# A change to a kernel

A Trainium2 kernel in raw Bass. Each change is traced through the code before it is run; then its result is given, and at the end why.

## The inputs

From the reference program:

~~~python
D_MODEL = 1024
BATCH = 1
SEQ = 512
DEPTH = 2
ROPE_THETA = 10000.0
QBLOCK = 128
NORM_EPS = 1e-6
NEG_INF = -1e30
MLA_HEADS = 8
MLA_Q_LORA = 384
MLA_KV_LORA = 256
MLA_NOPE = 64
MLA_ROPE = 32
MLA_V = 64
SWA_HEADS = 8
SWA_KV_HEADS = 2
SWA_HD = 64
SWA_WINDOW = 128
DIFF_HEADS = 4
DIFF_HD = 64
FOX_HEADS = 8
FOX_HD = 64
FORGET_BIAS_MEAN = 3.0
EVEN_WIDTH = MLA_HEADS * MLA_V + SWA_HEADS * SWA_HD
ODD_WIDTH = DIFF_HEADS * 2 * DIFF_HD + FOX_HEADS * FOX_HD
EVEN_SPLITS = [MLA_Q_LORA, MLA_KV_LORA, MLA_ROPE, SWA_HEADS * SWA_HD,
               SWA_KV_HEADS * SWA_HD, SWA_KV_HEADS * SWA_HD, EVEN_WIDTH]
ODD_SPLITS = [DIFF_HEADS * 2 * DIFF_HD, DIFF_HEADS * 2 * DIFF_HD, DIFF_HEADS * 2 * DIFF_HD,
              FOX_HEADS * FOX_HD, FOX_HEADS * FOX_HD, FOX_HEADS * FOX_HD, FOX_HEADS, ODD_WIDTH]
EVEN_IN = sum(EVEN_SPLITS)
ODD_IN = sum(ODD_SPLITS)
N_MIXERS = 2
CONV_WIDTH = 31
HGRN_HEADS = 8
HGRN_DK = D_MODEL // HGRN_HEADS
CHUNK = 64
D_FF = 4 * D_MODEL
def setup_inputs(seed=0):
    out = dict(first_inputs(seed))
    for name, value in second_inputs(seed + 1).items():
        if name != "x":
            out[name + "_2"] = value
    return out
def setup_inputs(seed=0):
    import zlib
    import numpy as np
    out = dict(_drawn_inputs(seed))
    spreads = {}
    factors = {'b_ada': 2.865,
     'g_pre': 4.902,
     'g_post': 6.233,
     'ev_q_norm': 8.0,
     'ev_kv_norm': 8.0,
     'ev_sinks': 8.0,
     'od_subln': 34.402,
     'norm1_g_2': 4.009,
     'ada_b_2': 2.728,
     'conv_dw_b_2': 21.962,
     'conv_ln_g_2': 5.139,
     'conv_ln_b_2': 43.147,
     'hgrn_lb_logits_2': 8.0,
     'hgrn_gn_g_2': 6.204,
     'norm2_g_2': 4.842}
    for name, (base, spread) in spreads.items():
        noise = np.random.default_rng([zlib.crc32(name.encode()), seed]).standard_normal(out[name].shape)
        drawn = base * np.exp(spread * noise) if base else spread * noise
        out[name] = __import__('jax').numpy.asarray(drawn.astype(out[name].dtype))
    for name, factor in factors.items():
        out[name] = (out[name] * factor).astype(out[name].dtype)
    return out
~~~

## The kernel

This version passes the check below. Parts that the changes do not touch are left out, as marked.

~~~python
import numpy as np
import concourse.bass as bass
from concourse import mybir
from contextlib import ExitStack
F32, F32R, BF16, U8 = mybir.dt.float32, mybir.dt.float32r, mybir.dt.bfloat16, mybir.dt.uint8
ALU, ACT, AX = mybir.AluOpType, mybir.ActivationFunctionType, mybir.AxisListType
P, S, D = 128, 512, 1024
C = D // P
NT = S // P
RING = 4
RAW_RING = 3
# ... lines 12 to 18 stand in the diff
TAPS = 31
# ... lines 20 to 22 left out
    at, where = 0, {}
# ... lines 24 to 27 left out
VECTORS, NV = columns([
# ... lines 29 to 32 left out
TABLES, NTAB = columns([("ident", P), ("ones", P), ("perm64", P), ("perm96", P), ("causal", P),
# ... lines 34 to 38 left out
        at, n = TABLES[name]
# ... lines 40 to 53 left out
    for name, dim, rows in (("64", 64, np.arange(P)), ("96", 32, np.arange(64, 96))):
# ... lines 55 to 80 left out
        at, n = VECTORS[name]
# ... lines 82 to 99 left out
def weight_tiles(I):
# ... lines 101 to 107 left out
    for rows in (slice(512, 1024), slice(0, 512)):
# ... lines 109 to 128 left out
    for n, t in enumerate(out):
# ... lines 130 to 136 stand in the diff
    return np.ascontiguousarray(np.broadcast_to(np.stack([I["c"][0], I["c_2"][0]])[None], (P, 2, D)))
N_TILES = 20 + 16 + 16 + 33 + 8 + 24 + 64 + 48 + 64
N_ADA = 144
PARTITION_END = 229344
class Signal:
    def __init__(self, sem):
        self.sem, self.total = sem, 0
    def take(self, n):
        m = Mark(self.sem, self.total)
        self.total += n
        return m
class Mark:
    def __init__(self, sem, base):
        self.sem, self.base = sem, base
    def at(self, k, less=0):
        return k + (self.base - less)
def build(nc, x_in, vec_in, tab_in, mask_in, w_in, ada_in, cond_in, out, upto=99):
    ctx = ExitStack()
    with ctx:
        sems = {}
        free_places = {"a_split": 2, "glu": 2}
        def signal(name):
            if name not in sems:
                sems[name] = Signal(ctx.enter_context(nc.semaphore(name)))
                sems[name].total = free_places.get(name, 0)
            return sems[name]
        def sb(name, shape, dt=F32):
            return ctx.enter_context(nc.sbuf_tensor(name, shape, dt))
        XT = sb("xT", [P, C, S])
        hh_at = (nc.sbuf_base + 31) // 32 * 32
        hl_at = hh_at + 4 * C * S
        HH, HL = sb("h_hi", [P, C, S], F32R), sb("h_lo", [P, C, S], F32R)
        assert nc.sbuf_base == hl_at + 4 * C * S
        RAW = sb("w_raw", [P, RAW_RING, D])
        WH, WL = sb("w_hi", [P, RING, D], F32R), sb("w_lo", [P, RING, D], F32R)
        ADA = sb("ada_raw", [P, ADA_RING, D])
        VEC, TAB = sb("vectors", [P, NV]), sb("tables", [P, NTAB])
        MASKS = sb("level_masks", [P, 2, len(LEVELS), P], U8)
        MOD, MODRAW = sb("mod", [P, N_ADA]), sb("mod_sums", [P, N_ADA])
        COND = sb("cond", [P, D])
        GAIN = sb("gains", [P, 64])
# ... lines 178 to 183 left out
        def view(kb, shape, size=None):
            n = int(np.prod(shape))
            a = AR[:, int(kb * 256):int(kb * 256) + n]
            if len(shape) == 1:
                return a
            names = "abcd"[:len(shape)]
            return a.rearrange(f"p ({' '.join(names)}) -> p {' '.join(names)}", **{names[i]: shape[i] for i in range(len(shape))})
        def place_at(name, offset, shape, dt=F32):
            return nc.alloc_sbuf_tensor_at(name, shape, dt, offset=offset)
        bank = [ctx.enter_context(nc.psum_tensor(f"bank{i}", [P, S], F32)) for i in range(8)]
        def vec(name, i=0, n=1):
            at, _ = VECTORS[name]
            return VEC[:, at + i:at + i + n]
        def tab(name, rows=slice(0, P), c0=0, n=None):
# ... lines 198 to 201 left out
        arrived = [ctx.enter_context(nc.semaphore(f"w_arrived{i}")) for i in range(RAW_RING)]
# ... lines 203 to 211 stand in the diff
        out_sent = ctx.enter_context(nc.semaphore("out_sent"))
        class Own:
            def __init__(self, name):
                self.sem, self.n = ctx.enter_context(nc.semaphore(name)), 0
# ... lines 216 to 219 left out
        def split_hi(eng, n):
            slot, raw, w = n % RING, n % RAW_RING, tile_width[n]
# ... lines 222 to 231 stand in the diff
        tile_width = []
        bank_read = {}
        def free_bank(pe, mark):
            if mark:
                pe.wait_ge(*mark)
        ada_given = [ADA_FIRST]
        def ada_next(tiles):
            places = {}
            for t in tiles:
                if ada_given[0] < N_ADA:
                    places[t] = (ada_given[0],)
                    ada_given[0] += 1
            return places
        class Stage:
# ... lines 246 to 248 left out
            def dve(self, e): pass
            def pool(self, e): pass
            def pe_step(self, e, i): self.pe(e)
            def act_step(self, e, i): self.act(e)
# ... lines 253 to 260 stand in the diff
                next_tile[0] += count
                tile_width.extend([K * M] * count)
                if isinstance(chunks, Mark):
                    chunks = [after(chunks, k) for k in range(K)]
# ... lines 265 to 271 left out
            def matmuls(self, t, ks):
                slot, o = (self.n0 + t) % RING, bank[self.banks[t]][0:self.M, :]
                for k in ks:
                    cols = slice(k * self.M, (k + 1) * self.M)
                    nc.tensor.matmul(o, WH[:, slot, cols], self.hi(k), start=(k == 0), stop=False)
# ... lines 277 to 291 stand in the diff
                        pe.wait_ge(self.chunks[k].sem, self.chunks[k].at(1))
                    last = self.matmuls(t, (k,))
                if p == self.parts - 1:
                    last.then_inc(tile_done, 1)
            def evacuate(self, eng, t):
# ... lines 297 to 303 stand in the diff
                    if self.parts == 1:
                        self.evacuate(act, t)
# ... lines 306 to 312 stand in the diff
                    t = t - 1 if p == 1 or t == self.count else -1
# ... lines 314 to 321 left out
        class Interleaved(Project):
# ... lines 323 to 329 stand in the diff
                    last.then_inc(tile_done, 1)
# ... lines 331 to 336 left out
        def plain_evac(dst, at, func=ACT.Copy, rows=slice(0, P)):
            place = dst if callable(dst) else lambda k: dst[:, k, :]
            def evac(eng, b, t, j, half, free):
                nc.scalar.activation(place(t + at)[rows, :], b[rows, :], func).then_inc(free.sem, 1)
# ... lines 341 to 358 stand in the diff
            slot = place % ADA_RING
            if a == 48:
                dve.wait_ge(cond_ready.sem, cond_ready.at(2))
            dve.wait_ge(ada_arrived[slot], 16 * (place // ADA_RING + 1))
            nc.vector.tensor_tensor_reduce(ADA[:, slot, :], ADA[:, slot, :], COND[:], 1.0, 0.0, ALU.mult, ALU.add,
                                           MODRAW[:, a:a + 1]).then_inc(ada_summed, 1)
        class ModBias(Stage):
            def __init__(self, first, end):
                self.first, self.end, self.read = first, end, signal("mod_ready").take(1)
            def dve(self, dve):
                dve.wait_ge(ada_summed, self.end)
                n = self.end - self.first
                nc.vector.tensor_tensor(MOD[:, self.first:self.end], MODRAW[:, self.first:self.end], vec("b_ada0", self.first, n), ALU.add).then_inc(self.read.sem, 1)
                dve.wait_ge(self.read.sem, self.read.at(1))
        def norm_scratch(kb):
            return view(kb, (2, S)), view(kb + 4, (2, S)), view(kb + 8, (2, S)), view(kb + 12, (S,)), view(kb + 14, (S,))
        class Norm(Stage):
# ... lines 376 to 437 left out
            def dve_step(self, dve, i):
# ... lines 439 to 472 left out
                if k >= 1:
# ... lines 474 to 476 left out
                    if self.func or not self.bias:
                        h = self.h if self.func else self.t
                        nc.vector.tensor_tensor(lo, h[:, j % 2, :], hi.bitcast(F32), ALU.subtract).then_inc(self.split.sem, 1)
                    else:
                        nc.vector.scalar_tensor_tensor(lo, self.t[:, j % 2, :], self.bias(j), hi.bitcast(F32), ALU.add, ALU.subtract).then_inc(self.split.sem, 1)
        schedule = []
        def run(s):
            for i in range(s.steps):
# ... lines 485 to 492 stand in the diff
                if self._act: self._act(e)
            def dve(self, e):
                if self._dve: self._dve(e)
        cond_ready = signal("cond_ready").take(2)
        consts_ready = signal("consts_ready").take(4)
# ... lines 498 to 520 stand in the diff
        class Tokens(Stage):
            def __init__(self, items, ready=(), banks=(6, 7)):
# ... lines 523 to 585 left out
            def __init__(self, items, on="pool"):
                self.items, self.on, self.steps = items, on, len(items)
                self.copied = signal("keys_copied_" + on).take(len(items))
# ... lines 589 to 757 left out
            def __init__(self, place):
                self.place = place
            def take(self, dve, g, read):
                nc.vector.tensor_copy(self.place(g), bank[7][:]).then_inc(read.sem, 1)
        class Gated:
            def __init__(self, n, gates, tmp, hi, lo, gated):
                self.gates, self.tmp, self.hi, self.lo, self.gated = gates, tmp, hi, lo, gated
                self.done = signal("out_split").take(n)
            def take(self, dve, g, read):
                dve.wait_ge(self.gated.sem, self.gated.at(g + 1))
                if g:
                    dve.wait_ge(self.done.sem, self.done.at(g))
                nc.vector.scalar_tensor_tensor(self.tmp[:], bank[7][:], 0.5, self.gates(g), ALU.mult, ALU.mult).then_inc(read.sem, 1)
                dve.wait_ge(read.sem, read.at(g + 1))
# ... lines 772 to 775 left out
        def weave(*tracks):
            order = []
            for n, (stage, start, every, *span) in enumerate(tracks):
                first, end = span or (0, stage.steps)
                order += [(start + every * (i - first), n, i, stage) for i in range(first, end)]
            for _, _, i, stage in sorted(order, key=lambda o: o[:3]):
                schedule.append((stage, i))
        def gate_gain(l):
            ready = signal("gains").take(1)
            def dve(d):
                nc.vector.tensor_tensor(GAIN[:, 8:16], MOD[:, 24 * l + 16:24 * l + 24], vec("g_post", 8 * l, 8), ALU.mult).then_inc(ready.sem, 1)
                d.wait_ge(ready.sem, ready.at(1))
# ... lines 788 to 791 left out
            def dve(d):
                nc.vector.scalar_tensor_tensor(GAIN[:, 0:8], MOD[:, at + 8:at + 16], 1.0, vec("g_pre", 8 * l, 8), ALU.add, ALU.mult).then_inc(ready.sem, 1)
                d.wait_ge(ready.sem, ready.at(1))
# ... lines 795 to 797 left out
        class GateProject(Project):
            def __init__(self, count, K, M, hi, lo, place, **more):
                self.place, self.turned_on = place, signal("gate_tanh").take(count)
                Project.__init__(self, count, K, M, hi, lo, [], self.times, evac_engine="dve", **more)
            def times(self, dve, b, t, j, half, free):
                dve.wait_ge(self.turned_on.sem, self.turned_on.at(t + 1))
                nc.vector.scalar_tensor_tensor(self.place(t), self.place(t), 1.0, b[:], ALU.add, ALU.mult).then_inc(free.sem, 1)
            def act_step(self, act, i):
                Project.act_step(self, act, i)
                t, p = i // self.parts, i % self.parts
                if t and (p == 1 or t == self.count):
# ... lines 809 to 821 stand in the diff
                      ready=[(after(a1.free, 3), 2)], sums=7)
            tv = Tokens([(Z[:, SV, :], 0, P, VS, after(a1.free, SV))], banks=(6,))
            whole = slice(0, P)
# ... lines 825 to 831 stand in the diff
            swa_out = Gated(4, lambda g: G[:, 4 + g, :], tmp, lambda g: SH[:, g, :], lambda g: SL[:, g, :], gates.free)
            swa = Attention([([(Z[64 * (h % 2):64 * (h % 2) + 64, SQ + h // 2, :], Z[64 * (h % 2):64 * (h % 2) + 64, SV - h // 4, :])],
# ... lines 834 to 840 stand in the diff
            low = slice(64, 96)
            r1 = Rope([(Z[low, KR, :], low, None)] + [(Q[low, h, :], low, after(pq.free, h)) for h in range(8)], "perm96", "cos96", "sin96",
# ... lines 843 to 849 left out
            mla_out = Gated(4, lambda g: G[:, g, :], tmp, lambda g: HH[:, g, :], lambda g: HL[:, g, :], after(gates.free, 4))
            mla = Attention([([(Q[0:96, h, :], KV[0:96, h, :])], (lambda j, h=h: VM[:, j, h, :])) for h in range(8)], 96.0 ** -0.5,
                            mla_out, E, PT, ready=[(swa_out.done, 4)], made={h: (after(r1.roped, h + 1), after(spread.copied, h)) for h in range(8)})
# ... lines 853 to 861 stand in the diff
            return (np0.t_ready, C)
        xready = even_layer()
        class HeadNorm(Stage):
            def __init__(self, items, gates, hi, lo, scale, sq, tmp, sums, ready, gated, free):
# ... lines 866 to 924 left out
        class Split(Stage):
            def __init__(self, src, n, hi, lo, ready):
                self.src, self.n, self.hi, self.lo, self.ready = src, n, hi, lo, ready
                self.high, self.split = signal("o_hi").take(n), signal("o_split").take(n)
# ... lines 929 to 933 left out
            def dve(self, dve):
                for k in range(self.n):
                    dve.wait_ge(self.high.sem, self.high.at(k + 1))
                    nc.vector.tensor_tensor(self.lo[:, k, :], self.src[:, k, :], self.hi[:, k, :].bitcast(F32), ALU.subtract).then_inc(self.split.sem, 1)
        final, final_src = xready, XT[:]
        lam_init = 0.8 - 0.6 * float(np.exp(-0.3))
        def odd_layer(xready):
            mod_gain(1)
            n1 = run(Norm(XT, C, lambda k: GAIN[:, k:k + 1], lambda k: MOD[:, 24 + k:25 + k], HH, HL, 0, ready=[xready]))
# ... lines 943 to 949 stand in the diff
            u, mn, NF, products = Z[0:8, FF, :], view(4, (S,))[0:8, :], view(82, (S,))[0:8, :], view(6, (2, 64))
# ... lines 951 to 958 left out
                step(1, nc.vector.tensor_scalar(u, u, vec("forget")[0:8, :], None, ALU.add))
# ... lines 960 to 971 left out
            def forget_act(a):
# ... lines 973 to 976 left out
                a.wait_ge(fg.sem, fg.at(6))
# ... lines 978 to 984 stand in the diff
                             ready=[(fg, 11), (r1.roped, 8), (tv.copied, 4)], lam=lamcol, dv=P)
            a2 = Project(12, C, P, HH, HL, [], plain_evac(Z, FQ), ada=ada_next(range(12)), banks=(0, 1, 2), parts=4)
# ... lines 987 to 995 left out
                            made={2 * g: (after(a2.free, g), after(a2.free, 4 + g), after(tf.copied, g)) for g in range(4)})
# ... lines 997 to 1002 stand in the diff
            ol = lambda k: HL[:, k, :] if k < 4 else FL[:, k - 4, :]
            yp = run(Project(8, C, P, oh, ol, [(hn.split, 4)], plain_evac(Y, 0), chunks=[None] * 4 + [after(fox_out.done, k) for k in range(4)], ada=ada_next(range(8))))
# ... lines 1005 to 1018 stand in the diff
                g = MOD[:, bass.ds(t + gate_at, 1)]
                nc.vector.scalar_tensor_tensor(x, b[:], g, x, ALU.mult, ALU.add).then_inc(free.sem, 1)
# ... lines 1021 to 1026 stand in the diff
                squared, a_hi, a_split = signal("a_squared").take(8), signal("a_hi").take(8), signal("a_split").take(8)
                relued = signal("relued").take(8)
                def evac(eng, b, t, j, half, free, squared=squared, a_split=a_split, relued=relued):
                    eng.wait_ge(a_split.sem, a_split.at(t, less=1))
                    nc.scalar.activation(R2[:, j % 2, :], b[:], ACT.Relu).then_inc(free.sem, 1)
                    eng.wait_ge(free.sem, free.at(t, less=-1))
                    nc.scalar.activation(A2[:, j % 2, :], R2[:, j % 2, :], ACT.Square).then_inc(squared.sem, 1)
                def work(eng, t, j, half, squared=squared, a_hi=a_hi, a_split=a_split):
                    eng.wait_ge(squared.sem, squared.at(t, less=-1))
                    nc.vector.tensor_copy(AH[:, bass.ds(t, 1), :].rearrange("p a s -> p (a s)"), A2[:, j % 2, :]).then_inc(a_hi.sem, 1)
# ... lines 1037 to 1052 stand in the diff
            padded = signal("u_padded").take(2)
# ... lines 1054 to 1066 left out
            def conv_work(eng, t, j, half):
# ... lines 1068 to 1074 left out
                eng.wait_ge(glu.sem, glu.at(c, less=-1))
                at, _ = VECTORS["dw_w"]
                bat, _ = VECTORS["dw_b"]
                nc.vector.tensor_scalar(y, u[:, 0:S], VEC[:, bass.ds(c * TAPS + at, 1)], VEC[:, bass.ds(c + bat, 1)], ALU.mult, ALU.add).then_inc(taps.sem, 1)
                for tap in range(1, TAPS):
# ... lines 1080 to 1089 stand in the diff
                self.h, self.buf, self.projected, self.woven = h, buf, projected, woven
                self.gated, self.mixed, self.logged = signal("gate_sigmoid").take(2), signal("gate_mixed").take(2), signal("gate_logged").take(2)
                self.kmul = signal("k_scaled").take(2)
            def act(self, act):
                B, K, Q, GF = (self.buf[k] for k in "B K Q GF".split())
# ... lines 1095 to 1114 left out
                    nc.vector.tensor_scalar(self.buf["K"][:, d, :], self.buf["K"][:, d, :], om, None, ALU.mult).then_inc(self.kmul.sem, 1)
# ... lines 1116 to 1120 left out
            def __init__(self, head, SQ, R, T):
                self.head, self.SQ, self.R, self.T = head, SQ, R, T
                self.squared, self.summed, self.rooted, self.applied = (signal(k).take(1) for k in ("o_squared", "o_square_summed", "o_square_read", "o_applied"))
                self.scaled = signal("o_rstd").take(1)
# ... lines 1125 to 1139 left out
        class HgrnHead(Stage):
# ... lines 1141 to 1222 left out
            def dve(self, dve):
                def order3(a, c):
                    return a.rearrange("p (b c) -> p b c", c=c)
                for d in range(2):
                    B = self.B[:, d, :]
# ... lines 1228 to 1292 left out
        def lower_bounds():
# ... lines 1294 to 1316 left out
                nc.scalar.activation(STAT[:, 64:80], STAT[:, 64:80], ACT.Exp).then_inc(s2.sem, 1)
# ... lines 1318 to 1324 stand in the diff
                          E2=view(43, (S,)), AX=view(45, (6 * P,)), VT=view(48, (NT, P)), OS=view(50, (S,)), ET=STAT[:, 90:94])
            T, SQ, R = view(52, (S,)), view(54, (S,)), view(56, (S,))
            OH = view(60, (8, S))
            def head_buffers(h):
                at = 14 * (h % 2)
                return dict(shared, Q=view(at, (S,)), K=view(at + 2, (2, S)), B=view(at + 6, (2, S)), VF=view(at + 10, (S,)), GF=view(at + 12, (S,)))
            def head_evac(buf):
                places = [buf["Q"], buf["B"][:, 0, :], buf["B"][:, 1, :], buf["VF"], buf["GF"]]
# ... lines 1333 to 1339 stand in the diff
                gates = run(Gates(h, buf, pj.free, woven))
# ... lines 1341 to 1347 left out
                tv = run(Tokens([(buf["VF"], 0, P, buf["VT"], None)], ready=ready, banks=(6,)))
                woven = Interleaved(5, C, P, HH, HL, [], head_evac(head_buffers(h + 1))) if h < 7 else None
                head = run(HgrnHead(h, buf, gates, tv, last_norm, woven))
                pj = woven
            run(Do(dve=head.add_directions))
            norm = run(HgrnNorm(head, SQ, R, T))
# ... lines 1354 to 1360 stand in the diff
        if upto >= 3:
# ... lines 1362 to 1374 left out
        @block.sync
# ... lines 1376 to 1382 stand in the diff
                slot = place % ADA_RING
                if place >= ADA_RING:
# ... lines 1385 to 1395 stand in the diff
            assert order == list(range(ADA_FIRST, N_ADA))
# ... lines 1397 to 1403 stand in the diff
                    sp.dma_start(COND[:], cond_in[:, 1, :]).then_inc(cond_in_sbuf, 16)
                if a is not None and a + ADA_RING < N_ADA:
                    modulation(a + ADA_RING)
            sp.wait_ge(final[0].sem, final[0].at(final[1]))
            sp.dma_start(out.rearrange("(c p) s -> p c s", p=P), final_src).then_inc(out_sent, 16)
            sp.wait_ge(out_sent, 16)
        @block.tensor
        def _(pe):
            pe.sem_inc(tile_done, RING)
            for name, places in free_places.items():
                if name in sems:
                    pe.sem_inc(sems[name].sem, places)
# ... lines 1416 to 1418 left out
        def _(act):
            for s, i in schedule:
# ... lines 1421 to 1427 stand in the diff
        def _(pool):
# ... lines 1429 to 1433 left out
    I = {k: np.ascontiguousarray(v) for k, v in inputs.items()}
# ... lines 1435 to 1450 left out
~~~

## The check

Each version is built for the chip and then run in the instruction-level simulator with its race detector on. The run must end, and the outputs must be finite and agree with the reference within bounds. A version can fail by a data race, a semaphore race, a deadlock, NaN or inf, wrong values, a read of memory that it has not written, or a refusal by the build. The simulator fills memory that was never written with NaN and refuses most reads of bytes that still belong to an earlier tile. The race detector takes semaphore waits and drains, with what follows from them, as order. Queue order serves between TensorE's matmuls and transposes, except in the row-tile case below; on another engine it does not order a compute instruction's write after an earlier compute instruction's read, whatever the distance. It also counts as data races, when nothing orders them, two engines on one PSUM bank and 32-partition quadrant, reads included; two matmuls from different row tiles of one tiling mode into one bank and quadrant; and two Pool instructions in which different Q7 cores both read or both write the same 16 partitions, the cores being counted from each operand's start partition. A wait on an engine's compute instruction covers its earlier compute instructions. Most reads of SBUF or PSUM bytes last written under another tensor's name are refused, padding included.

## Change 1, to the kernel above

~~~diff
--- before.py
+++ after.py
@@ -12,7 +12,6 @@
 AHEAD = RING - 1
 ADA_RING = 2
 ADA_FIRST = 16
-MOD_LATE = 89
 EPS = 1e-6
 MASKED = -1e30
 LEVELS = (64, 32, 16, 8, 4, 2, 1)
@@ -130,7 +129,8 @@
         full[n, :, :t.shape[1]] = t
     return full
 def ada_tiles(I):
-    out = [I["w_ada"][l][:, 128 * j:128 * j + 128].T for l in (0, 1) for j in range(24)]
+    first = [j for k in range(C) for j in (k, C + k)] + list(range(2 * C, 24))
+    out = [I["w_ada"][l][:, 128 * j:128 * j + 128].T for l in (0, 1) for j in (first if l == 0 else range(24))]
     out += [I["ada_w_2"][l][:, 128 * j:128 * j + 128].T for l in (0, 1) for j in range(48)]
     return np.ascontiguousarray(np.stack(out))
 def cond_rows(I):
@@ -203,9 +203,12 @@
         ada_arrived = [ctx.enter_context(nc.semaphore(f"ada_arrived{i}")) for i in range(ADA_RING)]
         first_ada = [ctx.enter_context(nc.semaphore(f"first_ada{i}")) for i in range(ADA_FIRST // 2)]
         cond_in_sbuf = ctx.enter_context(nc.semaphore("cond_in_sbuf"))
+        x_here = Mark(ctx.enter_context(nc.semaphore("x_here")), 0)
+        ones_here = Mark(ctx.enter_context(nc.semaphore("ones_here")), 0)
         vectors_in = ctx.enter_context(nc.semaphore("vectors_in"))
         inputs_in = ctx.enter_context(nc.semaphore("inputs_in"))
         w_hi_ready = ctx.enter_context(nc.semaphore("w_hi_ready"))
+        first_lo_ready = ctx.enter_context(nc.semaphore("first_lo_ready"))
         w_lo_ready = ctx.enter_context(nc.semaphore("w_lo_ready"))
         tile_done = ctx.enter_context(nc.semaphore("tile_done"))
         ada_summed = ctx.enter_context(nc.semaphore("ada_summed"))
@@ -222,10 +225,12 @@
             eng.wait_ge(arrived[raw], 16 * (n // RAW_RING) + 16)
             eng.wait_ge(tile_done, n + 1)
             nc.scalar.activation(WH[:, slot, 0:w], RAW[:, raw, 0:w], ACT.Copy).then_inc(w_hi_ready, 1)
+        def lower_half(n):
+            return (first_lo_ready, n + 1) if n < AHEAD else (w_lo_ready, n - AHEAD + 1)
         def split_lo(eng, n):
             slot, raw, w = n % RING, n % RAW_RING, tile_width[n]
             eng.wait_ge(w_hi_ready, n + 1)
-            nc.vector.tensor_tensor(WL[:, slot, 0:w], RAW[:, raw, 0:w], WH[:, slot, 0:w].bitcast(F32), ALU.subtract).then_inc(w_lo_ready, 1)
+            eng.tensor_tensor(WL[:, slot, 0:w], RAW[:, raw, 0:w], WH[:, slot, 0:w].bitcast(F32), ALU.subtract).then_inc(lower_half(n)[0], 1)
         def after(mark, k):
             return Mark(mark.sem, mark.base + k)
         next_tile = [0]
@@ -253,8 +258,9 @@
             def dve_step(self, e, i): self.dve(e)
             def pool_step(self, e, i): self.pool(e)
         class Project(Stage):
-            def __init__(self, count, K, M, hi, lo, ready, evac, evac_engine="act", dve_work=None, chunks=None, ada=None, banks=(0, 1, 2, 3), parts=1):
-                self.ada, self.parts, self.steps = ada or {}, parts, count * parts + (1 if parts > 1 else 0)
+            def __init__(self, count, K, M, hi, lo, ready, evac, evac_engine="act", dve_work=None, chunks=None, ada=None, banks=(0, 1, 2, 3), parts=1, outer=1):
+                self.ada, self.parts, self.outer = ada or {}, parts, outer
+                self.steps = count * parts + (1 if parts > 1 else 0) - (outer - 1)
                 self.n0, self.count, self.K, self.M = next_tile[0], count, K, M
                 self.hi = hi if callable(hi) else lambda k: hi[:, k, :]
                 self.lo = lo if callable(lo) else lambda k: lo[:, k, :]
@@ -277,15 +283,32 @@
                     nc.tensor.matmul(o, WH[:, slot, cols], self.lo(k), start=False, stop=False)
                     last = nc.tensor.matmul(o, WL[:, slot, cols], self.hi(k), start=False, stop=(k == self.K - 1))
                 return last
+            def place_of(self, i):
+                t, p = i // self.parts, i % self.parts
+                return (t + self.outer - 1 if i else 0), p
+            def first_tiles(self, pe):
+                for k in range(self.K):
+                    for t in range(self.outer):
+                        if k == 0:
+                            pe.wait_ge(*lower_half(self.n0 + t))
+                            free_bank(pe, self.before[t])
+                        if t == 0 and self.chunks[k]:
+                            pe.wait_ge(self.chunks[k].sem, self.chunks[k].at(1))
+                        last = self.matmuls(t, (k,))
+                        if k == self.K - 1:
+                            last.then_inc(tile_done, 1)
             def pe_step(self, pe, i):
-                t, p = i // self.parts, i % self.parts
+                t, p = self.place_of(i)
                 if t == self.count:
                     return
                 if i == 0:
                     for m, k in self.ready:
                         pe.wait_ge(m.sem, m.at(k))
+                    if self.outer > 1:
+                        self.first_tiles(pe)
+                        return
                 if p == 0:
-                    pe.wait_ge(w_lo_ready, self.n0 + t + 1 + RING)
+                    pe.wait_ge(*lower_half(self.n0 + t))
                     free_bank(pe, self.before[t])
                 for k in range(p * self.K // self.parts, (p + 1) * self.K // self.parts):
                     if self.chunks and t == 0 and self.chunks[k]:
@@ -297,7 +320,10 @@
                 eng.wait_ge(tile_done, self.n0 + t + 1 + RING)
                 self.evac(eng, bank[self.banks[t]], t, t % RING, t // 2, self.free)
             def act_step(self, act, i):
-                t, p = i // self.parts, i % self.parts
+                t, p = self.place_of(i)
+                for t in range(self.outer) if i == 0 else (t,):
+                    self.act_tile(act, t, p)
+            def act_tile(self, act, t, p):
                 if t < self.count and p == 0 and self.n0 + t + AHEAD < N_TILES:
                     split_hi(act, self.n0 + t + AHEAD)
                 if self.who == "act":
@@ -306,7 +332,10 @@
                     elif t and (p == 1 or t == self.count):
                         self.evacuate(act, t - 1)
             def dve_step(self, dve, i):
-                t, p = i // self.parts, i % self.parts
+                t, p = self.place_of(i)
+                for t in range(self.outer) if i == 0 else (t,):
+                    self.dve_tile(dve, t, p)
+            def dve_tile(self, dve, t, p):
                 if t < self.count and p == min(1, self.parts - 1) and self.n0 + t + AHEAD < N_TILES:
                     split_lo(dve, self.n0 + t + AHEAD)
                 if self.parts > 1:
@@ -323,7 +352,7 @@
             def pe_part(self, pe, t, part):
                 n = self.n0 + t
                 if part == 0:
-                    pe.wait_ge(w_lo_ready, n + 1 + RING)
+                    pe.wait_ge(*lower_half(n))
                     free_bank(pe, self.before[t])
                 last = self.matmuls(t, range(part * self.K // 4, (part + 1) * self.K // 4))
                 if part == 3:
@@ -341,18 +370,23 @@
             return evac
         class FirstAda(Stage):
             def __init__(self):
-                self.read = signal("mod_ready").take(1)
-            def dve(self, dve):
-                dve.wait_ge(cond_ready.sem, cond_ready.at(1))
-                dve.wait_ge(vectors_in, 16)
-                for t in range(ADA_FIRST):
-                    if t % 2 == 0:
-                        dve.wait_ge(first_ada[t // 2], 16)
+                self.steps = C
+                self.read = signal("mod_ready").take(C)
+                self.gained = signal("gains").take(C)
+            def dve_step(self, dve, k):
+                if k == 0:
+                    dve.wait_ge(cond_ready.sem, cond_ready.at(1))
+                    dve.wait_ge(vectors_in, 16)
+                dve.wait_ge(first_ada[k], 16)
+                for part in range(2):
+                    t, to = 2 * k + part, C * part + k
                     nc.vector.tensor_tensor_reduce(first_tiles[:, t, :], first_tiles[:, t, :], COND[:], 1.0, 0.0, ALU.mult, ALU.add,
-                                                   MODRAW[:, t:t + 1]).then_inc(ada_summed, 1)
-                dve.wait_ge(ada_summed, ADA_FIRST)
-                nc.vector.tensor_tensor(MOD[:, 0:ADA_FIRST], MODRAW[:, 0:ADA_FIRST], vec("b_ada0", 0, ADA_FIRST), ALU.add).then_inc(self.read.sem, 1)
-                dve.wait_ge(self.read.sem, self.read.at(1))
+                                                   MODRAW[:, to:to + 1]).then_inc(ada_summed, 1)
+                dve.wait_ge(ada_summed, 2 * k + 2)
+                nc.vector.tensor_tensor(MOD[:, k:C + k + 1:C], MODRAW[:, k:C + k + 1:C], vec("b_ada0", k, C + 1)[:, ::C], ALU.add).then_inc(self.read.sem, 1)
+                dve.wait_ge(self.read.sem, self.read.at(k + 1))
+                nc.vector.tensor_scalar(GAIN[:, k:k + 1], MOD[:, C + k:C + k + 1], 1.0, vec("g_pre", k), ALU.add, ALU.mult).then_inc(self.gained.sem, 1)
+                dve.wait_ge(self.gained.sem, self.gained.at(k + 1))
         first_tiles = view(0, (ADA_FIRST, D))
         def ada_tile(dve, a):
             place = a - ADA_FIRST
@@ -485,8 +519,10 @@
                 schedule.append((s, i))
             return s
         class Do(Stage):
-            def __init__(self, pe=None, act=None, dve=None):
-                self._pe, self._act, self._dve = pe, act, dve
+            def __init__(self, pe=None, act=None, dve=None, pool=None):
+                self._pe, self._act, self._dve, self._pool = pe, act, dve, pool
+            def pool(self, e):
+                if self._pool: self._pool(e)
             def pe(self, e):
                 if self._pe: self._pe(e)
             def act(self, e):
@@ -498,23 +534,21 @@
         def setup_act(act):
             act.wait_ge(cond_in_sbuf, 16)
             nc.scalar.activation(COND[:], COND[:], ACT.Silu).then_inc(cond_ready.sem, 1)
-            act.wait_ge(vectors_in, 16)
-            act.wait_ge(inputs_in, 48)
+        def first_hi(act):
             for n in range(AHEAD):
                 split_hi(act, n)
+        def first_lo(pool):
+            for n in range(AHEAD):
+                split_lo(pool, n)
         def setup_dve(dve):
-            dve.wait_ge(vectors_in, 16)
-            dve.wait_ge(inputs_in, 48)
+            dve.wait_ge(inputs_in, 32)
             for i, name in enumerate(("ident", "causal", "before")):
                 nc.vector.tensor_copy(BM[:, i, :], tab(name)).then_inc(consts_ready.sem, 1)
             nc.vector.tensor_copy(MASKS[:].rearrange("p a b c -> p (a b c)"), view(64, (2 * len(LEVELS) * P,))).then_inc(consts_ready.sem, 1)
-            for n in range(AHEAD):
-                split_lo(dve, n)
         def constants_pe(pe):
-            pe.wait_ge(inputs_in, 48)
+            pe.wait_ge(inputs_in, 32)
             pe.wait_ge(consts_ready.sem, consts_ready.at(4))
-        run(FirstAda())
-        run(Do(None, setup_act, setup_dve))
+        run(Do(None, setup_act))
         def second_cond_act(act):
             act.wait_ge(cond_in_sbuf, 32)
             nc.scalar.activation(COND[:], COND[:], ACT.Silu).then_inc(cond_ready.sem, 1)
@@ -809,13 +843,13 @@
                     act.wait_ge(tile_done, self.n0 + t + RING)
                     nc.scalar.activation(self.place(t - 1), bank[self.banks[t - 1]][:], ACT.Tanh, scale=0.5).then_inc(self.turned_on.sem, 1)
         def even_layer():
-            run(Do(pe=constants_pe))
-            mod_gain(0)
-            n1 = run(Norm(XT, C, lambda k: GAIN[:, k:k + 1], lambda k: MOD[:, k:k + 1], HH, HL, 0))
+            n1 = Norm(XT, C, lambda k: GAIN[:, k:k + 1], lambda k: MOD[:, k:k + 1], HH, HL, 0,
+                      scratch=(view(72, (2, S)), view(76, (2, S)), None, view(80, (S,)), None), ready=[(x_here, 16), (ones_here, 16)])
+            weave((n1, -1, 0.1, 0, C), (FirstAda(), 0, 1), (n1, 1.5, 1, C, C + 1), (Do(act=first_hi, pool=first_lo), 1.6, 1), (n1, 2.6, 0.75, C + 1, 2 * C + 2))
             G, Q, KV, Z = view(0, (8, S)), view(16, (8, S)), view(32, (8, S)), view(48, (12, S))
             VM, VS, tmp = view(72, (NT, 8, 64)), view(80, (NT, P)), view(82, (S,))
             KR, SK, SV, SQ = 5, 6, 7, 8
-            a1 = Project(12, C, P, HH, HL, [], plain_evac(Z, 0), chunks=n1.split, ada=ada_next(range(12)))
+            a1 = Project(12, C, P, HH, HL, [], plain_evac(Z, 0), chunks=n1.split, ada=ada_next(range(12)), outer=3)
             nq = Norm(Z[:, 0:3, :], 3, lambda k: vec("q_norm", k), None, HH, HL, 0, scratch=(view(16, (2, S)), view(20, (2, S)), None, view(28, (S,)), None),
                       ready=[(a1.free, 3)], sums=6)
             nk = Norm(Z[:, 3:5, :], 2, lambda k: vec("kv_norm", k), None, HH, HL, 4, scratch=(view(24, (2, S)), view(72, (2, S)), None, view(30, (S,)), None),
@@ -825,7 +859,7 @@
             r2 = Rope([(Z[:, z, :], whole, after(a1.free, z)) for z in (SK, SQ, SQ + 1, SQ + 2, SQ + 3)], "perm64", "cos64", "sin64", view(44, (S,)), view(46, (S,)))
             keys = Copies([(Z[0:64, SV, :], Z[0:64, SK, :], (r2.roped, tv.copied)), (Z[64:128, SV, :], Z[0:64, SK, :], ()),
                            (Z[0:64, SK, :], Z[64:128, SK, :], ())], on="dve")
-            weave((a1, 0, 1), (nq, 3.2, 1, 0, 4), (nk, 6.4, 1, 0, 3), (r2, 7.3, 1, 0, 1), (tv, 8.4, 1), (keys, 8.5, 0.1), (r2, 9.3, 1, 1, 5))
+            weave((a1, 2, 1), (Do(constants_pe, None, setup_dve), 3.1, 1), (nq, 3.2, 1, 0, 4), (nk, 6.4, 1, 0, 3), (r2, 7.3, 1, 0, 1), (tv, 8.4, 1), (keys, 8.5, 0.1), (r2, 9.3, 1, 1, 5))
             SH, SL = place_at("swa_hi", arena_offset + 8 * 1024, [P, 4, S], F32R), place_at("swa_lo", arena_offset + 64 * 1024, [P, 4, S], F32R)
             late = lambda r: view(32 + 2 * r, (S,))
             gates = GateProject(8, C, P, HH, HL, lambda t: G[:, (t + 4) % 8, :], parts=4, ada=ada_next(range(8)))
@@ -834,7 +868,7 @@
                               (lambda j, h=h: VS[:, j, 64 * (h // 4):64 * (h // 4) + 64])) for h in range(8)], 64.0 ** -0.5,
                             swa_out, [late(r) for r in range(4)], [late(4), late(5)], ready=[(keys.copied, 3)], window=True, sink=True,
                             made={2 * g: (after(r2.roped, 1 + g),) for g in range(4)})
-            pq = Project(8, 3, 96, HH, HL, [(nq.split, 3)], plain_evac(Q, 0, rows=slice(0, 96)))
+            pq = Project(8, 3, 96, HH, HL, [(nq.split, 3)], plain_evac(Q, 0, rows=slice(0, 96)), ada=ada_next(range(0, 8, 2)))
             weave((swa, 0, 1), (gates, 0.3, 0.6), (nq, 20.4, 0.5, 4, 8), (nk, 22.4, 0.5, 3, 6), (pq, 24.6, 1))
             E, PT = [view(48 + 2 * r, (S,)) for r in range(4)], [view(56, (S,)), view(80, (S,))]
             pk = Project(8, 2, P, HH[:, 4:6, :], HL[:, 4:6, :], [(nk.split, 2)], plain_evac(KV, 0), banks=(0, 1))
@@ -853,9 +887,8 @@
             weave((mla, 0, 1), (pk, -5, 2), (r1, -3.8, 0.8, 0, 2), (tm, -3.5, 4), (spread, -2.2, 4), (r1, 1.2, 4, 2, 9), (y1, 11.3, 1.4))
             def add(eng, b, t, j, half, free):
                 nc.vector.tensor_tensor(Y(t), b[:], Y(t), ALU.add).then_inc(free.sem, 1)
-            y2 = run(Project(8, 4, P, HH, HL, [], add, evac_engine="dve", chunks=mla_out.done, ada=ada_next(range(8))))
-            run(ModBias(16, 48))
-            run(Do(act=second_cond_act))
+            y2 = run(Project(8, 4, P, HH, HL, [], add, evac_engine="dve", chunks=mla_out.done))
+            run(ModBias(16, 44))
             gate_gain(0)
             np0 = run(Norm(Y, C, lambda k: GAIN[:, 8 + k:9 + k], None, None, None, 0, ready=[(y2.free, 8)],
                            out=lambda k: XT[:, k, :], add=lambda k: XT[:, k, :]))
@@ -943,7 +976,7 @@
             G, Z = view(0, (8, S)), view(16, (25, S))
             DQ, DK, FF, DV, FQ, FK, FV = 0, 4, 8, 9, 13, 17, 21
             DVT, FVT = view(66, (NT, 4 * P)), view(74, (NT, 4 * P))
-            a1 = Project(13, C, P, HH, HL, [], plain_evac(Z, 0), chunks=n1.split, ada=ada_next(range(13)))
+            a1 = Project(13, C, P, HH, HL, [], plain_evac(Z, 0), chunks=n1.split, ada=ada_next((0, 1, 2, 3, 7, 8, 9, 10, 11, 12)), outer=3)
             whole = slice(0, P)
             r1 = Rope([(Z[:, i, :], whole, after(a1.free, i)) for i in range(8)], "perm64", "cos64", "sin64", view(0, (S,)), view(2, (S,)))
             tv = Tokens([(Z[:, DV + i, :], 0, P, DVT[:, :, i * P:(i + 1) * P], after(a1.free, DV + i)) for i in range(4)])
@@ -978,7 +1011,7 @@
                 nc.scalar.activation(STAT[:, 42:44], STAT[:, 40:42], ACT.Exp).then_inc(fa.sem, 1)
             signal("forget_steps").total = fg.base + 11
             forget = Do(None, forget_act, forget_dve)
-            weave((a1, 0, 1), (r1, 1.3, 1), (forget, 9.5, 1), (tv, 10.4, 1))
+            weave((a1, 2, 1), (Do(act=second_cond_act), 4.9, 1), (r1, 2.3, 1), (forget, 9.5, 1), (tv, 10.4, 1))
             E, PT = [view(2 * r, (S,)) for r in range(6)], [view(12, (S,)), view(14, (S,))]
             diff = Attention([([(Z[64 * m:64 * m + 64, DQ + h, :], Z[64 * m:64 * m + 64, DK + h, :]) for m in range(2)],
                                (lambda j, h=h: DVT[:, j, h * P:(h + 1) * P])) for h in range(4)], 64.0 ** -0.5, Keep(lambda h: Z[:, DV + h, :]), E, PT,
@@ -997,6 +1030,7 @@
             hn = HeadNorm([(Z[:, DV + h, :], vec("subln")) for h in range(4)], lambda h: G[:, h, :], lambda h: HH[:, h, :], lambda h: HL[:, h, :],
                           0.5 * (1.0 - lam_init), [view(66, (S,)), view(68, (S,))], view(70, (S,)), 3, (diff.out_read, 1), after(gates.free, 4), gates.n0 + 8 + RING)
             weave((fox, 0, 1), (gates, 0.2, 0.85), (hn, 2.4, 1, 0, 4), (hn, 6.4, 1, 4, 5), (hn, 8.4, 1, 5, 9), (hn, 29.4, 1, 9, 13))
+            run(ModBias(44, 48))
             gate_gain(1)
             Y = view(50, (8, S))
             oh = lambda k: HH[:, k, :] if k < 4 else FH[:, k - 4, :]
@@ -1005,14 +1039,13 @@
             np0 = run(Norm(Y, C, lambda k: GAIN[:, 8 + k:9 + k], None, None, None, 0, ready=[(yp.free, 8)],
                            out=lambda k: XT[:, k, :], add=lambda k: XT[:, k, :]))
             return (np0.t_ready, C)
-        def mod_gain2(l):
-            at = 48 + 48 * l
-            ready = signal("gains").take(2)
+        def mod_gain2(l, second):
+            at, to, norm = 48 + 48 * l + 24 * second, 16 + 8 * second, ("norm1", "norm2")[second]
+            ready = signal("gains").take(1)
             def dve(d):
-                nc.vector.scalar_tensor_tensor(GAIN[:, 16:24], MOD[:, at + 8:at + 16], 1.0, vec("norm1", 8 * l, 8), ALU.add, ALU.mult).then_inc(ready.sem, 1)
-                nc.vector.scalar_tensor_tensor(GAIN[:, 24:32], MOD[:, at + 32:at + 40], 1.0, vec("norm2", 8 * l, 8), ALU.add, ALU.mult).then_inc(ready.sem, 1)
-                d.wait_ge(ready.sem, ready.at(2))
-            run(Do(None, lambda a: a.wait_ge(ready.sem, ready.at(2)), dve))
+                nc.vector.scalar_tensor_tensor(GAIN[:, to:to + 8], MOD[:, at + 8:at + 16], 1.0, vec(norm, 8 * l, 8), ALU.add, ALU.mult).then_inc(ready.sem, 1)
+                d.wait_ge(ready.sem, ready.at(1))
+            run(Do(None, lambda a: a.wait_ge(ready.sem, ready.at(1)), dve))
         def residual(gate_at):
             def evac(eng, b, t, j, half, free):
                 x = XT[:, bass.ds(t, 1), :].rearrange("p a s -> p (a s)")
@@ -1021,6 +1054,9 @@
             return evac
         def mlp(l, xr):
             at = 48 + 48 * l
+            if l == 0:
+                run(ModBias(82, 90))
+            mod_gain2(l, 1)
             n2 = run(Norm(XT, C, lambda k: GAIN[:, 24 + k:25 + k], lambda k: MOD[:, at + 24 + k:at + 25 + k], HH, HL, 0, ready=[xr]))
             R2, A2 = view(0, (2, S)), view(4, (2, S))
             for g in range(4):
@@ -1037,16 +1073,16 @@
                     eng.wait_ge(a_hi.sem, a_hi.at(t, less=-1))
                     nc.vector.tensor_tensor(AL[:, bass.ds(t, 1), :].rearrange("p a s -> p (a s)"), A2[:, j % 2, :],
                                             AH[:, bass.ds(t, 1), :].rearrange("p a s -> p (a s)").bitcast(F32), ALU.subtract).then_inc(a_split.sem, 1)
-                run(Project(8, C, P, HH, HL, [], evac, dve_work=work, chunks=n2.split if g == 0 else None, ada=ada_next(range(8))))
+                run(Project(8, C, P, HH, HL, [], evac, dve_work=work, chunks=n2.split if g == 0 else None, ada=ada_next(range(8)), outer=3 if g == 0 else 1))
                 if l == 0 and g == 0:
-                    run(ModBias(MOD_LATE, 96))
+                    run(ModBias(90, 96))
                 p2 = run(Project(8, C, P, AH, AL, [], residual(at + 40), evac_engine="dve", chunks=a_split, ada=ada_next(range(7))))
             return (p2.free, 8)
         AH = nc.alloc_sbuf_tensor_at("a_hi_t", [P, 8, S], F32R, offset=arena_offset + 48 * 1024)
         AL = nc.alloc_sbuf_tensor_at("a_lo_t", [P, 8, S], F32R, offset=arena_offset + 64 * 1024)
         def conv_layer(xready):
-            run(ModBias(48, MOD_LATE))
-            mod_gain2(0)
+            run(ModBias(48, 82))
+            mod_gain2(0, 0)
             n1 = run(Norm(XT, C, lambda k: GAIN[:, 16 + k:17 + k], lambda k: MOD[:, 48 + k:49 + k], HH, HL, 0, ready=[xready]))
             W = S + 2 * PAD
             U, Y, SG = view(0, (8, W)), view(18, (8, S)), view(36, (2, S))
@@ -1080,10 +1116,10 @@
                     eng.wait_ge(taps.sem, taps.at(c * TAPS, less=-tap))
                     nc.vector.scalar_tensor_tensor(y, u[:, tap:tap + S], VEC[:, bass.ds(c * TAPS + (at + tap), 1)], y, ALU.mult, ALU.add).then_inc(taps.sem, 1)
                 eng.wait_ge(taps.sem, taps.at(c * TAPS, less=-TAPS))
-            pc = Project(16, C, P, HH, HL, [], conv_evac, dve_work=conv_work, chunks=n1.split)
+            pc = Project(16, C, P, HH, HL, [], conv_evac, dve_work=conv_work, chunks=n1.split, outer=2)
             run(pc)
             ln = run(Norm(Y, C, lambda k: vec("ln_g", k), lambda k: vec("ln_b", k), HH, HL, 0, scratch_kb=0, ready=[(taps, 8 * TAPS)], func=ACT.Silu, layer=True))
-            pr = run(Project(8, C, P, HH, HL, [], residual(48 + 16), evac_engine="dve", chunks=ln.split))
+            pr = run(Project(8, C, P, HH, HL, [], residual(48 + 16), evac_engine="dve", chunks=ln.split, ada=ada_next(range(8)), outer=3))
             return (pr.free, 8)
         class Gates(Stage):
             def __init__(self, h, buf, projected, woven):
@@ -1318,7 +1354,7 @@
             run(Do(None, act, dve))
         def hgrn(xr):
             run(ModBias(96, N_ADA))
-            mod_gain2(1)
+            mod_gain2(1, 0)
             lower_bounds()
             n1 = run(Norm(XT, C, lambda k: GAIN[:, 16 + k:17 + k], lambda k: MOD[:, 96 + k:97 + k], HH, HL, 0, ready=[xr]))
             shared = dict(A=view(28, (S,)), DX=view(30, (2, S)), X=view(34, (2, S)), QS=view(38, (6 * P,)), KE=view(41, (S,)),
@@ -1333,7 +1369,7 @@
                 def evac(eng, b, t, j, half, free):
                     nc.scalar.activation(places[t], b[:], ACT.Copy).then_inc(free.sem, 1)
                 return evac
-            pj = run(Project(5, C, P, HH, HL, [], head_evac(head_buffers(0)), chunks=n1.split))
+            pj = run(Project(5, C, P, HH, HL, [], head_evac(head_buffers(0)), chunks=n1.split, outer=3))
             woven, head, norm = None, None, None
             for h in range(8):
                 buf = head_buffers(h)
@@ -1354,7 +1390,7 @@
             run(Do(dve=lambda dve: norm.apply(dve, OH[:, 7, :], vec("gn", 7), head_buffers(7)["GF"])))
             last = (norm.applied, 1)
             so = run(Split(OH, C, HH, HL, ready=[last]))
-            pr = run(Project(8, C, P, HH, HL, [], residual(96 + 16), evac_engine="dve", chunks=so.split))
+            pr = run(Project(8, C, P, HH, HL, [], residual(96 + 16), evac_engine="dve", chunks=so.split, outer=3))
             return (pr.free, 8)
         if upto >= 2:
             final = xready = odd_layer(xready)
@@ -1376,7 +1412,8 @@
         def _(sp):
             def weight(n):
                 raw = n % RAW_RING
-                sp.wait_ge(w_lo_ready, RING + 1 + n - RAW_RING)
+                if n >= RAW_RING:
+                    sp.wait_ge(*lower_half(n - RAW_RING))
                 sp.dma_start(RAW[:, raw, 0:tile_width[n]], w_in[n, :, 0:tile_width[n]]).then_inc(arrived[raw], 16)
             def modulation(a):
                 place = a - ADA_FIRST
@@ -1385,11 +1422,14 @@
                     sp.wait_ge(ada_summed, a - ADA_RING + 1)
                 sp.dma_start(ADA[:, slot, :], ada_in[a, :, :]).then_inc(ada_arrived[slot], 16)
             sp.dma_start(COND[:], cond_in[:, 0, :]).then_inc(cond_in_sbuf, 16)
+            sp.dma_start(XT[:], x_in.rearrange("(c p) s -> p c s", p=P)).then_inc(x_here.sem, 16)
+            sp.dma_start(VEC[:], vec_in).then_inc(vectors_in, 16)
+            sp.dma_start(TAB[:, 0:2 * P], tab_in[:, 0:2 * P]).then_inc(ones_here.sem, 16)
             for g in range(ADA_FIRST // 2):
                 sp.dma_start(first_tiles[:, 2 * g:2 * g + 2, :], ada_in[2 * g:2 * g + 2, :, :].rearrange("a p m -> p a m")).then_inc(first_ada[g], 16)
-            sp.dma_start(VEC[:], vec_in).then_inc(vectors_in, 16)
-            sp.dma_start(XT[:], x_in.rearrange("(c p) s -> p c s", p=P)).then_inc(inputs_in, 16)
-            sp.dma_start(TAB[:], tab_in).then_inc(inputs_in, 16)
+                if 2 <= g < 2 + RAW_RING:
+                    weight(g - 2)
+            sp.dma_start(TAB[:, 2 * P:], tab_in[:, 2 * P:]).then_inc(inputs_in, 16)
             sp.dma_start(view(64, (2 * len(LEVELS) * P,)), mask_in).then_inc(inputs_in, 16)
             ada_behind = {s.n0 + t: a for s, i in schedule if i == 0 and isinstance(s, Project) for t, tiles in s.ada.items() for a in tiles}
             order = [ada_behind[n] for n in sorted(ada_behind)]
@@ -1397,7 +1437,8 @@
             for a in range(ADA_FIRST, ADA_FIRST + ADA_RING):
                 modulation(a)
             for n in range(N_TILES):
-                weight(n)
+                if n >= RAW_RING:
+                    weight(n)
                 a = ada_behind.get(n - RING)
                 if a == 47:
                     sp.wait_ge(ada_summed, 48)
@@ -1421,7 +1462,6 @@
                 s.act_step(act, i)
         @block.vector
         def _(dve):
-            dve.sem_inc(w_lo_ready, RING)
             for s, i in schedule:
                 s.dve_step(dve, i)
         @block.gpsimd
~~~

### Trace

1. The diff, hunk by hunk.
- `MOD_LATE` goes. `ada_tiles` reorders layer 0 to 0,8,1,9,...,7,15, then 16..23.
- New semaphores: `x_here`, `ones_here`, `first_lo_ready`. `lower_half(n)` selects a semaphore and count. `split_lo` uses `eng`.
- `Project` gets `outer`, `place_of`, `first_tiles`, `act_tile`, `dve_tile`. `Interleaved` uses `lower_half`.
- `FirstAda` becomes 8 steps writing MODRAW, MOD and GAIN columns. `Do` gets `pool`.
- Setup is cut up: `first_hi`, `first_lo` and `setup_dve` move into weaves, and `inputs_in` is now 32.
- `n1` of the even layer gets scratch at kb 72, 76 and 80, and is woven with `FirstAda`.
- Modulation tiles are redistributed, with ModBias ranges 16-44, 44-48, 48-82, 82-90, 90-96. The second Silu of COND moves into the odd layer.
- `mod_gain2` is split in two. `outer` is 2 or 3 on several projects.
- SP's DMA order changes, and the `w_lo_ready` prime is dropped.

2. Lower-half counts. With AHEAD=3, tiles 0..2 count on `first_lo_ready` as 1, 2, 3; tile 3 is `w_lo_ready` 1, tile 4 is 2. The prime is gone, and the offsets with RING are gone from the PE, `Interleaved` and SP. SP's `weight(3)` waits `lower_half(0)`, that is Pool's first subtraction, which itself waited `w_hi_ready` 1; both readers of RAW slot 0 are covered. `weight(6)` waits `lower_half(3)`, `w_lo_ready` 1. Each semaphore has one incrementing engine. WL slot 0 is rewritten for tile 4 by the DVE after `w_hi_ready` 5, which needed `tile_done` 5, tile 0 finished; the PE had waited for Pool there. Closed.

3. Is the Pool instruction legal? `eng.tensor_tensor(WL, RAW, WH.bitcast(F32), subtract)` has only SBUF operands over partitions from 0, so the Trainium skill's ban on PSUM for GpSimd is not touched. The three outputs are different slots and no Pool instruction reads another's output, so the warning about unsynchronised Q7 cores does not bite. `Do.pool` is called with the Pool engine.

4. `outer=3`, run by hand. Step 0 on the PE: for k=0..7, tiles 0, 1, 2 into banks 0, 1, 2, `start` at k=0 per bank, `tile_done` on each k=7. Could the third tile's weights be missing? Tile n0+2 is split in the previous project's last step (n0-1+3), or by `first_lo` for n0=0. ACT: `split_hi(n0+3)` waits tile n0-1, evacuates 0; `split_hi(n0+4)` waits tile n0; `split_hi(n0+5)` waits tile n0+1. None is needed by `first_tiles`. Slots n0..n0+2 and n0+3 are four different slots of RING 4. Step 1 gives t=3; the last step of a count of 12 is i=9, t=11; for count 5, i=2, t=4; for count 16 with `outer=2`, i=14, t=15. Nothing is skipped. With `parts=4` and `outer=1` `place_of` is the old pair. The DVE keeps the order split, evacuate, work, ada per tile. Closed.

5. MLP and conv with `outer`: ACT's `a_split.at(t, less=1)` still waits on DVE work of earlier tiles, and the DVE does these in tile order within the step. The PE's first step needs only chunks, banks and weight halves that were split before it, so no cycle forms.

6. `FirstAda` step k: DMA tiles 2k, 2k+1 hold columns k and 8+k, by `[j for k ... (k, C+k)]`. MODRAW columns k and 8+k are written, then `ada_summed` 2k+2 is waited. `MOD[:, k:C+k+1:C]` names k and k+8; the bias slice of nine with step 8 also names two. For k=7 these are 7 and 15. GAIN k is (MOD[8+k]+1)*g_pre[k], the former formula. VEC is waited in step 0.

7. Does the norm read GAIN before it is written? Its apply steps 9.. stand at 2.6+0.75j, `FirstAda` j at j. For j=7 that is 7.85 against 7; j=0 is 2.6 against 0. The DVE waits `gained` each step. The removed `mod_gain(0)` may have carried an ACT wait; ACT's bias use follows a DVE-produced scratch value, whose semaphore covers the earlier MOD write. The norm's ACT lines are left out, as is any VEC column it might take for epsilon; the verdict does not rest on them.

8. Arena. `first_tiles` takes kb 0-64, masks 64-71, n1's scratch 72-76, 76-80, 80-82: disjoint. Z is 48-72. ACT writes Z tile 0 after all eight splits, hence after DVE's last `FirstAda`. Could Z tile 8 (kb 64) overwrite the masks before `setup_dve` copies them at 3.1? The PE executes `constants_pe` at 3.1, waiting `consts_ready` 4, before tile 4 and so before tile 8; ACT waits tile 8's `tile_done`. Ordered.

9. Inputs. `ones` occupies columns P..2P, within the first TAB DMA; `ready` carries 16 for x and 16 for ones through `Mark.at`. The remaining TAB and the masks make `inputs_in` 32, matching both waits. Rope, tokens and causal uses start after 3.1, and tile 6's completion comes after the PE's wait. SP's initial DMAs and weights 0..2 have no waits, so no start-up cycle.

10. Modulation counts. 16+12 (a1)+8 (gates)+4 (pq) = 40. y1's count is left out; the old total of 48 with y2's 8 makes it 4, giving 44 = `ModBias(16, 44)`. Odd: 10+12+8+8 = 38, so 82; the old 48+13+12+8+8 = 89 agrees with `MOD_LATE`, so the hidden gates count holds. Conv `pr` adds 8: 90. MLP g=0 adds 8: 98, above 96. The rest reach 144. Uses: layer 1 gain needs 32:40, bias 24:32, both below 44; gate 40:48 follows `ModBias(44, 48)`. Conv gate 64:72 is below 82. MLP norm2 needs 72:80 and 80:88, below 90; its gate 88:96 follows `ModBias(90, 96)`.

11. The second COND. Tiles 0..3 of odd a1 carry 44..47, tile 7 carries 48. SP at n0+7 issues the weight (needs `lower_half(n0+4)`, done in step 0), then waits `ada_summed` 48, reached by the DVE at position 3, then loads COND. Does ACT's Silu at 4.9 block anything needed for that? ACT has already done t=3 and t=4, whose weights n0+6 and n0+7 were issued before SP's wait. The DVE needs `cond_ready` 2 only at position 7. No cycle; the DMA over COND follows the last reader.

12. Ring of ADA: `modulation(a+2)` at tile(a)+4 waits sum a. For pq's even tiles, 38 is issued four tiles after tile(36), which is the very tile that carries 38: the weight ahead of it in SP's queue needs only the split of tile(36)+1, already done. Tile order equals construction order, so SP's assertion holds; gates end at 19.5, before pq at 24.6.

13. Weighing. The riskiest new access is ACT's write of Z over the mask staging, closed by `pe.wait_ge(consts_ready.sem, consts_ready.at(4))` at 3.1. Next is the ACT side of the early norm, whose lines are left out. No fault is established, so the forecast is a pass.

Verdict before the run: it passes the check (chance of passing: 80 in 100).

### Result

The version passed the check. It also gave the right result on a Trainium2 chip.

## Why change 1 passed

A near version failed with a data race:

~~~text
RaceCondition: Single-core race (core 0)
READ(tables) without proper synchronization with prior op WRITE(tables) that updates ones_here to 16, but this READ only waited on ones_here >= 0. The prior op is SDMA packets on HWDGE queue of SP (qSPDynamicHW) engines 0,1,2,3,4,5,6,7,8,9,10,11,12,13,14,15 (#3 on engine 0).
Prior Instruction I-63 :  SP DMACopy out=[dt.float32@tables_set:[[2816, 128], [1, 256]]] in=[dt.float32@tables_dram_set:[[2816, 128], [1, 256]]] queue=qSPDynamicHW mode=Copy oob_is_err=True cce_op=AluOpType.bypass single_packet=False ant_dge_precooked=True  update:S[ones_here]+=16
[cut]
~~~

From that version to this one (the hunks that bear on the fault; 7 others are left out):

~~~diff
--- before.py
+++ after.py
@@ -842,5 +845,5 @@
         def even_layer():
             n1 = Norm(XT, C, lambda k: GAIN[:, k:k + 1], lambda k: MOD[:, k:k + 1], HH, HL, 0,
-                      scratch=(view(72, (2, S)), view(76, (2, S)), None, view(80, (S,)), None), ready=[(x_here, 16)])
+                      scratch=(view(72, (2, S)), view(76, (2, S)), None, view(80, (S,)), None), ready=[(x_here, 16), (ones_here, 16)])
             weave((n1, -1, 0.1, 0, C), (FirstAda(), 0, 1), (n1, 1.5, 1, C, C + 1), (Do(act=first_hi, pool=first_lo), 1.6, 1), (n1, 2.6, 0.75, C + 1, 2 * C + 2))
             G, Q, KV, Z = view(0, (8, S)), view(16, (8, S)), view(32, (8, S)), view(48, (12, S))
~~~

The easiest break was the split of the `TAB` load. The first norm now starts before the bulk inputs, and `ones` arrives by its own DMA, `TAB[:, 0:2 * P]`, which signals only `ones_here`. The last table DMA and the masks signal `inputs_in`, whose waits come later.

What keeps it right is `ready=[(x_here, 16), (ones_here, 16)]`.

The near version had only `(x_here, 16)`. Its message names I-63, a write of 256 columns of `tables` that updates `ones_here` to 16, and a `READ(tables)` that waited only on `ones_here >= 0`. The reader is cut off. It is likely the norm's sum matmul on `ones`; the norm's own lines are left out. `(x_here, 16)` cannot stand in: SP issues that DMA before the table's, the Trainium skill's DMA page says a shared queue does not order one DMA's write after another's, and that only the full 16, not a partial count, means all of a DMA's data has landed. The message fits this here: the write updates `ones_here` to 16, and the read waited only on `ones_here >= 0`.

Seven other hunks between the two versions are not printed. The near run stopped at the table race and shows nothing about them.

The trace in hindsight. The forecast was right. Step 9 decided it: it places `ones` in columns P..2P, inside the first table DMA, and finds the 16 for it in `ready`. It does not name the reader or say why `x_here` would not be enough, and step 13 ranks the mask staging as riskiest instead of this wait.

Recounted: 16+12+8+4+4 = 44, 44+38 = 82, then 90 and 98; the last gates step stands at 19.5.

Steps 7 and 10 rested on left-out lines: the norm's ACT side and y1's count. The pass settles the first for the simulator; the second also follows from the old total of 48.

To carry over. When one load is split into several DMAs with separate semaphores and a consumer is moved earlier, check that it waits for the full 16 on the semaphore of each part it reads, since a DMA issued earlier on the same queue does not show that this part's write has landed.
